# A change to a kernel

A Trainium2 kernel in raw Bass. Each change is traced through the code before it is run; then its result is given, and at the end why.

## The inputs

From the reference program:

~~~python
D_MODEL = 1024
BATCH = 1
SEQ = 1024
DEPTH = 1
CTX_LEN = 256
GRID_W = 64
MIX_WIDTH = D_MODEL
POOL_WIDTH = MIX_WIDTH // 2
POOL_GROUPS = 4
POOL_GROUP_W = POOL_WIDTH // POOL_GROUPS
POOL_WINDOWS = (2, 4, 8, 16)
GLA_WIDTH = MIX_WIDTH - POOL_WIDTH
GLA_HEADS = 4
GLA_DV = GLA_WIDTH // GLA_HEADS
GLA_DK = GLA_DV // 2
GLA_QK = GLA_HEADS * GLA_DK
GATE_RANK = 16
GATE_NORM = 16.0
CHUNK = 32
N_EXPERTS = 16
N_GROUPS = 4
EXPERTS_PER_GROUP = N_EXPERTS // N_GROUPS
TOP_K = 2
D_EXPERT = D_MODEL // 2
MOE_BLOCK = 128
N_MOD = 6
EPS = 1e-6
IN_SPLITS = (POOL_WIDTH, POOL_WIDTH + GLA_QK, POOL_WIDTH + 2 * GLA_QK,
             POOL_WIDTH + 2 * GLA_QK + GLA_WIDTH, POOL_WIDTH + 2 * GLA_QK + 2 * GLA_WIDTH)
IN_WIDTH = IN_SPLITS[-1] + 2 * GATE_RANK
kernel_name = "hybrid_pool_gla_moe_prefix_dit"
_drawn_inputs = setup_inputs
def setup_inputs(seed: int = 0) -> dict:
    key = jax.random.key(seed)
    ks = jax.random.split(key, 22)
    nrm = lambda kk, shape, scale: scale * jax.random.normal(kk, shape, jnp.float32)
    return {
        "x": nrm(ks[0], (BATCH, SEQ, D_MODEL), 1.0),
        "c": nrm(ks[1], (BATCH, D_MODEL), 1.0),
        "ctx": nrm(ks[2], (BATCH, CTX_LEN, D_MODEL), 1.0),
        "c_ctx": nrm(ks[3], (D_MODEL,), 1.0),
        "w_mod": nrm(ks[4], (DEPTH, D_MODEL, N_MOD * D_MODEL), 0.5 * D_MODEL ** -0.5),
        "b_mod": nrm(ks[5], (DEPTH, N_MOD * D_MODEL), 0.02),
        "norm1": 1.0 + nrm(ks[6], (DEPTH, D_MODEL), 0.05),
        "norm2": 1.0 + nrm(ks[7], (DEPTH, D_MODEL), 0.05),
        "w_in": nrm(ks[8], (DEPTH, D_MODEL, IN_WIDTH), D_MODEL ** -0.5),
        "w_gk2": nrm(ks[9], (DEPTH, 2, GATE_RANK, GLA_QK), GATE_RANK ** -0.5),
        "b_gk": nrm(ks[10], (DEPTH, 2, GLA_QK), 0.5),
        "w_pool": nrm(ks[11], (DEPTH, POOL_GROUPS, POOL_GROUP_W, POOL_GROUP_W), POOL_GROUP_W ** -0.5),
        "pool_scale": 1.0 + nrm(ks[12], (DEPTH, POOL_WIDTH), 0.1),
        "gla_gain": 1.0 + nrm(ks[13], (DEPTH, GLA_DV), 0.05),
        "w_out": nrm(ks[14], (DEPTH, MIX_WIDTH, D_MODEL), MIX_WIDTH ** -0.5),
        "w_router": nrm(ks[15], (D_MODEL, N_EXPERTS), D_MODEL ** -0.5),
        "router_bias": nrm(ks[16], (N_EXPERTS,), 0.01),
        "w1": nrm(ks[17], (DEPTH, N_EXPERTS, D_MODEL, D_EXPERT), D_MODEL ** -0.5),
        "w3": nrm(ks[18], (DEPTH, N_EXPERTS, D_MODEL, D_EXPERT), D_MODEL ** -0.5),
        "w2": nrm(ks[19], (DEPTH, N_EXPERTS, D_EXPERT, D_MODEL), D_EXPERT ** -0.5),
        "norm_f": 1.0 + nrm(ks[20], (D_MODEL,), 0.05),
    }
def setup_inputs(seed=0):
    import zlib
    import numpy as np
    out = dict(_drawn_inputs(seed))
    spreads = {}
    factors = {'ctx': 4.025, 'c_ctx': 4.714, 'gla_gain': 3.256}
    for name, (base, spread) in spreads.items():
        noise = np.random.default_rng([zlib.crc32(name.encode()), seed]).standard_normal(out[name].shape)
        drawn = base * np.exp(spread * noise) if base else spread * noise
        out[name] = __import__('jax').numpy.asarray(drawn.astype(out[name].dtype))
    for name, factor in factors.items():
        out[name] = (out[name] * factor).astype(out[name].dtype)
    return out
~~~

## The kernel

This version passes the check below. Parts that the changes do not touch are left out, as marked.

~~~python
from contextlib import ExitStack
import numpy as np
import concourse.bass as bass
from concourse import mybir
F32 = mybir.dt.float32
I32 = mybir.dt.int32
F32R = mybir.dt.float32r
ALU = mybir.AluOpType
ACT = mybir.ActivationFunctionType
AX = mybir.AxisListType
P = 128
D = 1024
KC = D // P
NX = 8
NCT = 2
NT = NX + NCT
# ... lines 17 to 20 left out
WINDOWS = (2, 4, 8, 16)
NG = len(WINDOWS)
HALF = 512
HEADS = 4
DV = 128
# ... lines 26 to 29 left out
COL_U, COL_Q, COL_V, COL_G, COL_R = 0, HALF, HALF + 2 * QK, 2 * HALF + 2 * QK, 3 * HALF + 2 * QK
LAG_L, LAG_C = 15, 17
R_STEPS = {7: (0, 4), 15: (4, 4), 18: (8, 2)}
# ... lines 33 to 38 stand in the diff
NB = MAXB + 1
UNIT = KC * HALF
BIG = 1.0e30
def box_inverse_counts():
    out = np.zeros((NG, GRID_H + GRID_W), np.float32)
# ... lines 44 to 49 left out
def hybrid_block(nc, x, c, ctx_in, c_ctx, w_mod, b_mod, norm1, norm2, w_in, w_gk2, b_gk, w_pool,
                 pool_scale, gla_gain, w_out, w_router, router_bias, w1, w3, w2, norm_f, inv_counts, out):
    with ExitStack() as stack:
        def sb(name, shape, dt=F32):
            return stack.enter_context(nc.sbuf_tensor(name, shape, dt))
        def sem(name):
            return stack.enter_context(nc.semaphore(name))
        ARENA = 49152
        with nc.sbuf_tensor("arena", [P, ARENA], F32) as arena:
            pass
        def at(off, pattern=None, n=None, **dims):
            v = arena[:, off:off + n]
            return v.rearrange(pattern, **dims) if pattern else v
        O_HX = 2 * UNIT
        O_S = O_HX + KC * NT * P
        PART = KC * HC
        O_T = PART
        with nc.sbuf_tensor("low_even", [P, PART], F32R) as low_even, nc.sbuf_tensor("hx_h", [P, NT, KC, P], F32R) as hx_h, \
                nc.sbuf_tensor("hx_l", [P, NT, KC, P], F32R) as hx_l, nc.sbuf_tensor("low_odd", [P, PART], F32R) as low_odd, nc.sbuf_tensor("high", [P, PART], F32R) as high_part:
            pass
        hx = [hx_h, hx_l]
        O_L = O_T + NT * D
        O_ODD = O_T + NT * 2 * D
        raw_part = [at(0, None, PART), at(O_ODD, None, PART)]
        low_part = [low_even, low_odd]
        early_mod = [at(O_T + 4 * D + j * UNIT, "p (k n) -> p k n", UNIT, k=KC) for j in range(4)]
        out_w = [at(h * UNIT, "p (k n) -> p k n", UNIT, k=KC) for h in range(2)]
        with nc.sbuf_tensor("lead_l", [P, O_L], F32), nc.sbuf_tensor("hx_f", [P, NT, KC, P], F32) as hx_f:
            pass
        hx_full = [hx_f[:, t] for t in range(NT)]
        free_h, free_l = O_T + NX * D, O_L + NX * D
        state_in = [at((free_h, free_l)[t // 4] + (t % 4) * HALF, "p (d a n) -> p d a n", HALF, d=2, a=2) for t in range(NX)]
        O_F = O_S + NX * HALF
        O_Q = O_F + 4096
        qdec = at(O_Q, "p (t d a i) -> p t d a i", NX * HALF, t=NX, d=2, a=2)
        O_K = O_Q + NX * HALF
        kdec = at(O_K, "p (t d a i) -> p t d a i", NT * HALF, t=NT, d=2, a=2)
        O_V = O_K + NT * HALF
        vals = at(O_V, "p (t n) -> p t n", NT * HALF, t=NT)
        O_G = O_V + NT * HALF
        gate = at(O_G, "p (t n) -> p t n", NX * HALF, t=NX)
        O_U = O_G + NX * HALF
        uT = at(O_U, "p (g t) -> p g t", NG * NX * P, g=NG)
# ... lines 93 to 99 left out
        with nc.sbuf_tensor("lead_u", [P, O_U], F32), nc.sbuf_tensor("rank_w", [P, KC, RANK2], F32) as w_r:
            pass
        with nc.sbuf_tensor("lead_v1", [P, O_Q + 4 * HALF], F32), nc.sbuf_tensor("high_v1", [P, PART], F32R) as high_v1:
            pass
        with nc.sbuf_tensor("lead_q", [P, O_G], F32), nc.sbuf_tensor("high_q", [P, PART], F32R) as high_q:
# ... lines 105 to 107 left out
        sq0 = at(O_U + 256, None, D)
        small_rows = at(O_U + 1280, None, P)[0:85]
        silu_p = at(O_U + 1408, "p (k n) -> p k n", KC * RANK2, k=KC)
        w_gk = at(O_U + 2304, "p (d n) -> p d n", 2 * QK, d=2)[0:33]
        rT = at(O_U + 2816, None, NT * P)[0:33]
        boxa = at(free_h, "p (r w) -> p r w", 2048, r=32)
        boxb = at(free_l, "p (r w) -> p r w", 2048, r=32)
        smask = at(O_K + NX * HALF, "p (h d n) -> p h d n", 1024, h=2, d=2)
# ... lines 116 to 121 stand in the diff
        hx2 = at(O_F + D, "p (s n) -> p s n", 2 * D, s=2)
        hx2T = at(O_F + 3 * D, None, D)
        cmpb = at(O_G, "p (b e) -> p b e", NB * NE, b=NB)
        slotw = at(O_G + D + 2 * NX * P + 2 * NX * NB, "p (s b) -> p s b", 2 * NX * NB, s=2 * NX)
        with nc.sbuf_tensor("lead_columns", [P, O_G + D], F32), \
                nc.sbuf_tensor("onehot", [P, 2 * NX, P], F32R) as onehot, nc.sbuf_tensor("slotv", [P, 2 * NX, NB], F32R) as slotv:
            pass
# ... lines 129 to 156 left out
        small = sb("small", [P, 85])
# ... lines 158 to 160 left out
        silu_c = sb("silu_c", [P, KC])
# ... lines 162 to 164 left out
        stat = sb("stat", [P, 4 * NT + 8])
        expo = sb("expo", [P, 4])
        dec1 = sb("dec1", [P, NT, 2, 2])
        dec2 = sb("dec2", [P, NT, 2, 2])
        dec = sb("dec", [P, NT, 2, 2])
        state = sb("state", [P, 2, 2, DV])
# ... lines 171 to 173 left out
        wp = sb("wp", [P, NG, P])
        macc = wp[:, :, :].rearrange("p g n -> p (g n)")
        icnt = sb("icnt", [P, NG, GRID_H + GRID_W])
        w_rt = sb("w_rt", [P, KC, NE])
        bias_b = sb("bias_b", [P, NE])
        ps = stack.enter_context(nc.psum_tensor("ps", [P, 8, 512], F32))
        PADS = NX * P
# ... lines 181 to 205 stand in the diff
                return unit.rearrange("p (k n) -> p k n", k=KC)[:, :, k * 256:(k + 1) * 256]
            return unit[:, k * (UNIT // 2):(k + 1) * (UNIT // 2)]
        def link(eng, chain, ins):
            name, count = chain
            count[0] += 1
            ins.then_inc(S[name], 1)
            eng.wait_ge(S[name], count[0])
# ... lines 213 to 273 left out
            else:
                nv += 1
                evac[n] = ("ev_v", nv)
# ... lines 277 to 282 stand in the diff
            return list(zip(fwd, bwd))
        NTE = NX * NE
        rt = {}
        rt_at = O_U
# ... lines 287 to 323 left out
        def _(sp):
            def load_rows(t):
                src = x[0, t * P:(t + 1) * P, :] if t < NX else ctx_in[0, (t - NX) * P:(t - NX + 1) * P, :]
                sp.dma_start(rows[t], src).then_inc(row_loaded[t], 16)
            def load_mod(j):
                sp.dma_start(early_mod[j], wmod_v[:, :, j * HALF:(j + 1) * HALF]).then_inc(mod_loaded[j], 16)
            def load_part(m):
                if m == 2:
                    sp.wait_ge(S["mod_turned"], 1)
                    sp.wait_ge(S["ss_ready"], NT)
                elif m >= 3:
                    sp.wait_ge(S["proj_done"], part_end[m - 2])
                col = parts[m][1]
                sp.dma_start(raw_for(m).rearrange("p (k n) -> p k n", k=KC), win_v[:, :, col:col + HC]).then_inc(part_loaded[m % 2], 16)
            def load_late(q):
                if q >= 2:
                    sp.wait_ge(S["late_used"], q - 1)
                else:
                    sp.wait_ge(S["mod_turned"], 1)
                col, k = (4 + q // 4) * HALF, 2 * (q % 4)
                sp.dma_start(late_in[:, q % 2], wmod_v[:, k:k + 2, col:col + HALF]).then_inc(late_loaded[q % 2], 16)
# ... lines 345 to 352 left out
            for t in range(3, NT):
                if t >= 8:
                    sp.wait_ge(S["turned"], t - 7)
# ... lines 356 to 361 left out
            load_part(5)
            load_part(6)
            load_part(7)
# ... lines 365 to 370 stand in the diff
                    if first and n < 2:
# ... lines 372 to 382 stand in the diff
                    sp.dma_start(raw[:, (n % PLACES) * UNIT:][:, 0:UNIT].rearrange("p (k n) -> p k n", k=k),
                                 w[0, bass.ds(e, 1)].rearrange("o (k p) n -> p (o k) n", p=P)).then_inc(w_loaded[j], 16)
            for e in range(PLACES):
                load_expert(e, e, first=True)
            with sp.Fori(1, NE // PLACES) as group:
                for turn in range(PLACES):
                    load_expert(group * PLACES + turn, turn)
            for done in w_split:
                sp.wait_ge(done, 2 * NE)
            sp.wait_ge(S["moe_done"], 1)
            for t in range(NX):
                sp.dma_start(x2[:, t, :], x_dram[t * P:(t + 1) * P, :]).then_inc(row_loaded[t], 16)
            for t in range(NX):
                sp.wait_ge(S["fout_ready"], t + 1)
                sp.dma_start(out[0, t * P:(t + 1) * P, :], x2[:, t, :]).then_inc(stored[t % 2], 16)
            for par in range(2):
                sp.wait_ge(stored[par], 16 * NX // 2)
        @block.gpsimd
        def _(pool):
# ... lines 402 to 464 left out
            for t in range(NX + 1):
# ... lines 466 to 470 left out
                if t >= 1:
                    u = t - 1
                    pool.wait_ge(S["ss2_ready"], u + 1)
                    link(pool, bc, pool.tensor_scalar(stat[:, NT + u:NT + u + 1], stat[:, u:u + 1], 1.0 / D, EPS, ALU.mult, ALU.add))
                    pool.tensor_tensor(stat[:, 2 * NT + u:2 * NT + u + 1], stat[:, NT + u:NT + u + 1], expo[:, 0:1], ALU.pow)\
                        .then_inc(S["pow2_ready"], 1)
                    pool.wait_ge(S["pow2_ready"], u + 1)
            for par in range(2):
                pool.wait_ge(hx2_stored[par], 16 * NX // 2)
            pool.wait_ge(S["pads_stored"], 16 * 2)
# ... lines 481 to 494 stand in the diff
            gather(0)
            pool.wait_ge(S["table_ready"], 1)
# ... lines 497 to 503 stand in the diff
            pool.wait_ge(S["y_ready"], 4)
            add_rows(0, 0)
            with pool.Fori(0, NB // 2) as pair:
                i = pair * 2
                for s in range(2):
                    with pool.If(i + (s + 1) < nb):
                        b = i + (s + 1)
                        with pool.If(b + 1 < nb):
# ... lines 512 to 518 stand in the diff
            pool.wait_ge(S["y_added"], 16 * nb)
            pool.sem_inc(S["moe_done"], 1)
            for t, n in FIN_GROUPS:
                pool.wait_ge(S["fss_ready"], t + n)
                link(pool, bc, pool.tensor_scalar(stat[:, NT + t:NT + t + n], stat[:, t:t + n], 1.0 / D, EPS, ALU.mult, ALU.add))
                pool.tensor_tensor(stat[:, 2 * NT + t:2 * NT + t + n], stat[:, NT + t:NT + t + n], expo[:, 0:n], ALU.pow)\
                    .then_inc(S["fpow_ready"], n)
        @block.scalar
        def _(act):
            act.dma_start(small_rows[0:8, :], c.rearrange("o (k p) -> (o k) p", p=P)).then_inc(S["small_loaded"], 16)
            act.dma_start(small_rows[8:16, :], c_ctx.rearrange("(k p) -> k p", p=P)).then_inc(S["small_loaded"], 16)
            act.dma_start(small_rows[16:24, :], norm1.rearrange("o (k p) -> (o k) p", p=P)).then_inc(S["small_loaded"], 16)
            act.dma_start(small_rows[24:32, :], norm2.rearrange("o (k p) -> (o k) p", p=P)).then_inc(S["small_loaded"], 16)
            act.dma_start(small_rows[32:80, :], b_mod.rearrange("o (k p) -> (o k) p", p=P)).then_inc(S["small_loaded"], 16)
            act.dma_start(small_rows[80:84, :], pool_scale.rearrange("o (k p) -> (o k) p", p=P)).then_inc(S["small_loaded"], 16)
            act.dma_start(small_rows[84:85, :], gla_gain).then_inc(S["small_loaded"], 16)
            act.wait_ge(S["small_ready"], 1)
# ... lines 536 to 542 stand in the diff
                act.activation(sq0, rows[t], ACT.Square, accum_out=stat[:, t:t + 1])\
                    .then_inc(S["ss_ready"], 1)
                act.wait_ge(S["ss_ready"], t + 1)
            def mod_out(j):
                act.wait_ge(S["mod_used"], j + 1)
                act.activation(mod_rows[:, j * HALF:(j + 1) * HALF], ps[:, 4 + j, :], ACT.Copy).then_inc(S["mod_row"], 1)
            def hx_out(t):
                if t == 0:
                    act.wait_ge(S["mod_ready"], 2)
# ... lines 552 to 557 left out
            def hx_high(t):
                act.wait_ge(S["hx_a"], t + 1)
                act.wait_ge(S["hx_v"], t + 1)
                act.activation(hx_h[:, t], hx_full[t], ACT.Copy).then_inc(S["hx_high"], 1)
            def part_high(m, i):
# ... lines 563 to 565 left out
                act.activation(piece(high_for(m)[:, :], m, i), piece(raw_for(m), m, i), ACT.Copy).then_inc(S["part_high"], 1)
            def ev(n):
                act.wait_ge(S["proj_done"], n + 1)
            def decays(t):
# ... lines 570 to 574 left out
                act.activation(spl[:, t % 4, :], spl[:, t % 4, :], ACT.Exp, scale=-1.0).then_inc(S["lg_exp"], 1)
# ... lines 576 to 635 left out
            for n in range(NT + 1):
                if n < NT:
                    act.wait_ge(S["kt_done"], n + 1)
                    if n >= 1:
                        act.wait_ge(S["kv_done"], n)
                    act.activation(ktok[:, :, :, :].rearrange("p d a n -> p (d a n)"), ps[:, 4, :], ACT.Copy).then_inc(S["kt_ready"], 1)
# ... lines 642 to 649 stand in the diff
            act.dma_start(hx2T, norm2.partition_broadcast(P)).then_inc(S["bcast_loaded"], 16)
            def turned_out(u, h):
                act.wait_ge(S["hx2_turned"], 2 * u + h + 1)
                if h == 0 and u >= 1:
                    act.wait_ge(S["logit_done"], u)
                act.activation(hx2T[:, h * HALF:(h + 1) * HALF], ps[:, 7, :], ACT.Copy).then_inc(S["hx2T_ready"], 1)
            def mixed_pool(g):
                for h in range(2):
# ... lines 658 to 663 stand in the diff
            act.preload_act_table(ACT.Sigmoid)
# ... lines 665 to 672 stand in the diff
                    turned_out(u, 0)
                if t < NX:
                    for h in range(2):
                        act.wait_ge(S["o_done"], t + 1)
                        act.activation(sqg[:, h, :], ps[:, 2 + h, 0:256], ACT.Square).then_inc(S["osq_ready"], 1)
# ... lines 678 to 702 stand in the diff
            def high(j, base, k):
                act.activation(half_of(j, w_hi[j][:, :], k), half_of(j, raw[:, bass.ds(base, UNIT)], k), ACT.Copy).then_inc(w_high[j], 1)
            for j in range(3):
                act.wait_ge(w_loaded[j], 16)
                for k in range(2):
                    high(j, j * UNIT, k)
            act.wait_ge(S["table_ready"], 1)
            nb = act.value_load(tabs[0:1, T_NB:T_NB + 1], min_val=1, max_val=MAXB)
            def turn_out(b):
                act.wait_ge(S["x_turned"], b + 1)
                act.activation(xTh[:, :], ps[:, 0:2, :].rearrange("p h n -> p (h n)"), ACT.Copy).then_inc(S["xh_ready"], 1)
            def gate_up(b):
                act.wait_ge(S["l1a"], b + 1)
                act.activation(hsil, ps[:, 2, :], ACT.Silu).then_inc(S["silu_done"], 1)
            def hidden_high(b, k):
                act.wait_ge(S["htb" if k else "hta"], b + 1)
                act.activation(hTh[:, k * 256:(k + 1) * 256], ps[:, 5, k * 256:(k + 1) * 256], ACT.Copy)\
                    .then_inc(S["hTh_b" if k else "hTh_a"], 1)
            def arrived(j, e):
                act.wait_ge(w_loaded[j], 16 * e + 32)
                act.sem_inc(S["load_seen"], 1)
            act.preload_act_table(ACT.Silu)
            turn_out(0)
            with act.Fori(0, NB // 2) as pair:
                i = pair * 2
                for s in range(2):
                    with act.If(i + s < nb):
                        b = i + s
                        e, word = entry(act, b)
                        with act.If(word > NE - 1):
                            place = [place_of(e, j) for j in range(3)]
                            arrived(0, e)
                            act.wait_ge(S["l1a_half"], b + 1)
                            act.sem_inc(S["load_seen"], 1)
# ... lines 737 to 740 left out
                            act.wait_ge(S["l1b"], b + 1)
                            act.sem_inc(S["load_seen"], 1)
# ... lines 743 to 745 left out
                            act.sem_inc(S["load_seen"], 1)
# ... lines 747 to 751 left out
                            act.sem_inc(S["load_seen"], 1)
                            high(2, place[2] * UNIT, 0)
                            act.wait_ge(S["l2_done"], b + 1)
                            act.sem_inc(S["load_seen"], 1)
# ... lines 756 to 762 left out
            act.wait_ge(S["moe_done"], 1)
            act.dma_start(nfb, norm_f.rearrange("(o n) -> o n", o=1).partition_broadcast(P)).then_inc(S["nf_loaded"], 16)
            for t in range(NX):
                act.wait_ge(row_loaded[t], 48)
                if t >= 1:
                    act.wait_ge(S["fss_ready"], t)
                act.activation(sqf, x2[:, t, :], ACT.Square, accum_out=stat[:, t:t + 1]).then_inc(S["fss_ready"], 1)
        @block.vector
        def _(dve):
            dve.memset(silu_p, 0.0).then_inc(S["pads_ready"], 1)
            dve.wait_ge(S["small_turned"], 1)
            dve.tensor_copy(small[:, :], ps[:, 7, 0:85]).then_inc(S["small_ready"], 1)
            dve.wait_ge(S["consts"], 2)
            dve.tensor_reduce(sel[:, :], ident[:, :].rearrange("p (g w) -> p w g", g=4)[:, 0:2, :], AX.X, ALU.add).then_inc(S["pads_ready"], 1)
# ... lines 777 to 787 left out
            def hx_low(t):
                dve.wait_ge(S["hx_high"], t + 1)
                dve.tensor_tensor(hx_l[:, t], hx_full[t], hx_h[:, t].bitcast(F32), ALU.subtract).then_inc(S["hx_low"], 1)
            def part_low(m, i):
                dve.wait_ge(S["part_high"], 2 * m + i + 1)
                dve.tensor_tensor(piece(low_part[m % 2][:, :], m, i), piece(raw_for(m), m, i),
                                  piece(high_for(m)[:, :], m, i).bitcast(F32), ALU.subtract).then_inc(S["part_split"], 1)
            scale_rows(0)
            scale_rows(1)
            dve.wait_ge(S["mod_turned"], 1)
            b_cols = small[:, 32:80].rearrange("p (s k) -> p s k", s=N_MOD)
            for w in range(2):
                dve.tensor_tensor(mod[:, 0:2, :, w], ps[:, 4, 0:32].rearrange("p (s k w) -> p s k w", s=2, w=2)[:, :, :, w],
                                  b_cols[:, 0:2, :], ALU.add).then_inc(S["mod_added"], 1)
            dve.wait_ge(S["mod_added"], 2)
            for w in range(2):
# ... lines 804 to 810 stand in the diff
            part_low(0, 1)
            hx_out(1)
            hx_low(1)
# ... lines 814 to 816 left out
            sc = ("s_chain", [0])
            mc = ("m_chain", [0])
            def late_sum(q):
# ... lines 820 to 832 left out
                dve.sem_inc(S["late_used"], 1)
                if part == 3:
                    dve.sem_inc(S["macc_ready"], 1)
            def late_row(i):
# ... lines 837 to 840 left out
                dve.tensor_tensor(mrow, ps[0:1, 7, :], bmod_row, ALU.add).then_inc(S["mrow_ready"], 1)
# ... lines 842 to 847 left out
            def softplus(t):
                dve.wait_ge(S["lg_ln"], t + 1)
                dve.scalar_tensor_tensor(out=spl[:, t % 4, :], in0=ps[:, 2 + t % 2, :], scalar=0.0, in1=spl[:, t % 4, :],
                                         op0=ALU.min, op1=ALU.subtract).then_inc(S["sp_ready"], 1)
# ... lines 852 to 937 left out
            for _ in pooling:
                pass
            dve.wait_ge(S["mrow_stored"], 16 * 8)
            link(dve, sc, dve.tensor_tensor(dec[:, :, :, :].rearrange("p t d a -> p (t d a)"), dec1[:, :, :, :].rearrange("p t d a -> p (t d a)"),
                                            dec2[:, :, :, :].rearrange("p t d a -> p (t d a)"), ALU.mult))
            for n, tt in enumerate(steps()):
                if n >= 1:
                    dve.wait_ge(S["state_step"], n)
                for d in range(2):
# ... lines 947 to 954 stand in the diff
                            ins = dve.tensor_scalar(state[:, d, a, :], state[:, d, a, :], dec[:, tt[d], d, a:a + 1], None, ALU.mult)
                    link(dve, sc, ins)
                dve.wait_ge(S["kv_done"], n + 1)
                for d in range(2):
                    t = tt[d]
                    for a in range(2):
                        kv = ps[:, 5, (2 * d + a) * P:(2 * d + a + 1) * P]
                        if n >= 1:
                            ins = dve.scalar_tensor_tensor(out=state[:, d, a, :], in0=kv, scalar=dec2[:, t, d, a:a + 1],
                                                           in1=state[:, d, a, :], op0=ALU.mult, op1=ALU.add)
                        else:
                            ins = dve.tensor_scalar(state[:, d, a, :], kv, dec2[:, t, d, a:a + 1], None, ALU.mult)
                ins.then_inc(S["state_step"], 1)
            def residual(u, h):
                cols = slice(h * HALF, (h + 1) * HALF)
# ... lines 970 to 978 stand in the diff
                        dve.tensor_tensor(smask[:, h].rearrange("p d (a i) -> p d a i", a=2), ps[:, h, :].rearrange("p (d a i) -> p d a i", d=2, a=2),
                                          mask[:, :, :].unsqueeze(2).broadcast_to([P, 2, 2, P]), ALU.mult).then_inc(S["sc_masked"], 1)
                    dve.wait_ge(S["sc_masked"], 2 * t + 2)
# ... lines 982 to 987 stand in the diff
                        link(dve, sc, dve.scalar_tensor_tensor(out=a2b, in0=a2b, scalar=1.0, in1=hx2T, op0=ALU.add, op1=ALU.mult))
                    dve.wait_ge(row_loaded[u], 32)
                    if u >= 2:
# ... lines 991 to 996 stand in the diff
                    dve.wait_ge(S["opow_ready"], t + 1)
                    if t >= 1:
                        dve.wait_ge(S["ot_done"], t)
                    on = onorm.rearrange("p (a h n) -> p a h n", a=2, h=2)
                    for h in range(2):
                        dve.tensor_tensor(on[:, :, h, :], ps[:, 2 + h, 0:256].rearrange("p (a n) -> p a n", a=2),
# ... lines 1003 to 1012 stand in the diff
            rc = ("r_chain", [0])
            v = lambda ins: link(dve, rc, ins)
            R = rt
            dve.wait_ge(S["y_done"], 2 * NX)
# ... lines 1017 to 1020 left out
            dve.wait_ge(S["rl_out"], NX)
# ... lines 1022 to 1049 left out
            dve.sem_inc(S["route_ready"], 1)
# ... lines 1051 to 1097 left out
            dve.sem_inc(S["slots_done"], 1)
            dve.wait_ge(S["rank_done"], 2)
            v(dve.tensor_scalar(pad_row[:, :], ps[:, 6, 256:256 + NB], 0.0, place_p[:, 0:1], ALU.is_ge, ALU.mult))
            dve.scalar_tensor_tensor(out=slot_tok[:, 0:NB], in0=ps[:, 6, 256:256 + NB], scalar=float(PADS), in1=pad_row[:, :],
                                     op0=ALU.add, op1=ALU.add).then_inc(S["tok_table"], 1)
            tables()
            dve.sem_inc(S["table_ready"], 1)
# ... lines 1105 to 1108 left out
            for par in range(2):
                dve.wait_ge(hx2_stored[par], 16 * NX // 2)
            dve.wait_ge(w_high[1], 1)
            dve.tensor_tensor(half_of(1, w3l[:, :], 0), half_of(1, raw[:, UNIT:2 * UNIT], 0), half_of(1, w3h[:, :], 0).bitcast(F32), ALU.subtract)\
# ... lines 1113 to 1116 left out
            def turn_out(b):
                dve.wait_ge(S["xh_ready"], b + 1)
                dve.tensor_tensor(xTl[:, :], ps[:, 0:2, :].rearrange("p h n -> p (h n)"), xTh[:, :].bitcast(F32), ALU.subtract)\
# ... lines 1120 to 1126 stand in the diff
                if k == 0:
                    dve.wait_ge(S["silu_done"], b + 1)
                dve.wait_ge(S["l1c" if k else "l1b"], b + 1)
                dve.tensor_tensor(hid[:, k * 256:(k + 1) * 256], hsil[:, k * 256:(k + 1) * 256], ps[:, 3 + k, 0:256], ALU.mult)\
                    .then_inc(S["hid_b" if k else "hid_a"], 1)
            def hidden_low(b, k):
                cols = slice(k * 256, (k + 1) * 256)
# ... lines 1134 to 1136 left out
            def weigh(b, s, pair):
                dve.wait_ge(S["l2_done"], b + 1)
                dve.wait_ge(S["y_free"], b + 1)
                for h in range(2):
                    cols = slice(h * HALF, (h + 1) * HALF)
                    dve.scalar_tensor_tensor(out=ysb[:, s, cols], in0=ps[:, 6 + h, :], scalar=slot_w[:, bass.ds(b, 1)],
                                             in1=g2b[:, cols], op0=ALU.mult, op1=ALU.mult).then_inc(S["y_ready"], 1)
# ... lines 1144 to 1181 left out
        def _(pe):
# ... lines 1183 to 1329 left out
            def mix_pooled(g):
# ... lines 1331 to 1333 left out
                for h in range(2):
                    if g >= 1:
                        pe.wait_ge(S["mixp_ready"], 2 * (g - 1) + h + 1)
# ... lines 1337 to 1363 left out
            def turn_outputs(t):
                pe.wait_ge(S["og_ready"], t + 1)
                if t >= 1:
                    pe.wait_ge(S["mixg_ready"], t)
                for h in range(HEADS):
                    ins = pe.transpose(ps[:, 4, h * P:(h + 1) * P], onorm[:, h * DV:(h + 1) * DV], ident[:, :])
# ... lines 1370 to 1385 stand in the diff
                    pe.wait_ge(S["hx2_ready"], u + 1)
                    if u >= 1:
                        pe.wait_ge(S["rl_out"], u)
                else:
                    pe.wait_ge(S["hx2T_ready"], 2 * u + 1)
                for k in range(4):
                    ins = pe.transpose(ps[:, 7, k * P:(k + 1) * P], hx2[:, u % 2, (4 * h + k) * P:(4 * h + k + 1) * P], ident[:, :])
                ins.then_inc(S["hx2_turned"], 1)
            def router(u):
                pe.wait_ge(S["hx2T_ready"], 2 * u + 2)
# ... lines 1396 to 1398 left out
                ins.then_inc(S["logit_done"], 1)
# ... lines 1400 to 1422 left out
            pe.wait_ge(S["rl_out"], NX)
# ... lines 1424 to 1440 left out
            pe.sem_inc(S["y_ready"], 2)
# ... lines 1442 to 1518 left out
~~~

## The check

Each version is built for the chip and then run in the instruction-level simulator with its race detector on. The run must end, and the outputs must be finite and agree with the reference within bounds. A version can fail by a data race, a semaphore race, a deadlock, NaN or inf, wrong values, a read of memory that it has not written, or a refusal by the build. The simulator fills memory that was never written with NaN and refuses most reads of bytes that still belong to an earlier tile.

## Change 1, to the kernel above

~~~diff
--- before.py
+++ after.py
@@ -33,6 +33,7 @@
 HC = HALF // 2
 QUARTERS = ([4 + q for q in range(16)] + [20 + q // 2 for q in range(16)])
 MID = P // 2
+GT = 3
 NE = 16
 NGR = 4
 MAXB = 31
@@ -116,6 +117,33 @@
         ssum = at(O_V + NX * HALF, "p (h n) -> p h n", HALF, h=2)
         onorm = at(O_V + NX * HALF + HALF, None, HALF)
         x2 = at(O_L, "p (t n) -> p t n", NX * D, t=NX)
+        x2_of = [at(O_L + (t % 2) * D, None, D) for t in range(NX)]
+        with nc.sbuf_tensor("wo_l", [P, 2, KC, HALF], F32R) as wo_l:
+            pass
+        with nc.sbuf_tensor("wo_f", [P, 2, KC, HALF], F32) as wo_f:
+            pass
+        with nc.sbuf_tensor("lead_uf", [P, O_U], F32), nc.sbuf_tensor("u_f", [P, NG, NX * P], F32) as u_f:
+            pass
+        with nc.sbuf_tensor("lead_uh", [P, O_L + 2 * D], F32), nc.sbuf_tensor("u_h", [P, NG, NX * P], F32R) as u_h, \
+                nc.sbuf_tensor("wo_hu", [P, NG, HALF], F32R) as wo_hu:
+            pass
+        with nc.sbuf_tensor("lead_sh", [P, free_h], F32), nc.sbuf_tensor("wo_hs", [P, GT, HALF], F32R) as wo_hs:
+            pass
+        with nc.sbuf_tensor("lead_qh", [P, O_Q], F32), nc.sbuf_tensor("wo_hq", [P, GT, HALF], F32R) as wo_hq:
+            pass
+        with nc.sbuf_tensor("lead_kh", [P, O_K], F32), nc.sbuf_tensor("wo_hk", [P, GT, HALF], F32R) as wo_hk, \
+                nc.sbuf_tensor("g_h", [P, NX - GT, HALF], F32R) as g_h:
+            pass
+        with nc.sbuf_tensor("lead_vh", [P, O_V], F32), nc.sbuf_tensor("wo_hv", [P, GT, HALF], F32R) as wo_hv:
+            pass
+        with nc.sbuf_tensor("lead_gl", [P, O_G], F32), nc.sbuf_tensor("g_l", [P, NX, HALF], F32R) as g_l, \
+                nc.sbuf_tensor("u_l", [P, NG, NX * P], F32R) as u_l:
+            pass
+        def wo_high(h, k):
+            if h == 0 and k < NG:
+                return wo_hu[:, k, :]
+            dead = 0 if k < NG else 1 + h
+            return (wo_hq, wo_hk, wo_hv, wo_hs)[k % NG][:, dead, :]
         g1b, a2b = (at(O_HX + i * D, None, D) for i in range(2))
         assert O_L == O_HX + UNIT
         s2b = at(O_F, None, D)
@@ -181,25 +209,25 @@
         hx_dram = nc.dram_tensor("hx_rows", [PADS + P, D], F32).ap()
         x_dram = nc.dram_tensor("x_rows", [PADS + P, D], F32).ap()
         m_dram = nc.dram_tensor("mod_rows_dram", [8, HALF], F32).ap()
-        names = """consts pads_ready silu_copied small_loaded small_turned small_ready silu_ready mod_used mod_row mod_turned mod_added mod_ready
+        names = """consts pads_ready small_loaded small_turned small_ready silu_ready mod_used mod_row mod_turned mod_added mod_ready
             late_used macc_ready mrow_done mrow_ready m_chain bmod_loaded mrow_stored bcast_loaded g2_loaded nf_loaded
             ss_ready pow_ready scaled turned hx_a hx_v hx_high hx_low part_high part_split half_used wp_loaded
             rw_loaded gk_loaded r_done rT_ready lg_done lg_abs lg_exp lg_ln sp_ready cum_done cum_read
             proj_done ev_a ev_v pool_w_loaded
-            kt_done kt_ready kv_done state_step state_saved s_chain
+            kt_done kt_ready kv_done state_step s_chain
             sc_done sc_masked s_summed o_done osq_ready oss_ready opow_ready on_ready og_ready ot_done mixg_ready
             box_chain pooled mixp_done mixp_ready
-            y_done gated x2_ready ss2_ready pow2_ready hx2_ready hx2_turned hx2T_ready logit_done rl_out
+            u_high u_split wo_high wo_split g_high g_split y_done gated x2_ready ss2_ready pow2_ready hx2_ready hx2_turned hx2T_ready logit_done rl_out
             r_chain route_ready rank_done slots_done tok_table table_ready
-            tok_ready tok_seen dst_ready dst_seen high_seen split_seen load_seen gathered x_turned xh_ready xT_ready l1a_half l1a l1b l1c silu_done hid_a hid_b hta htb
+            tok_ready dst_ready load_seen gathered x_turned xh_ready xT_ready l1a_half l1a l1b l1c silu_done hid_a hid_b hta htb
             hTh_a hTh_b hT_a hT_b
-            l2_half l2_done pads_stored x2_stored y_ready y_added y_free moe_done
+            l2_half l2_done pads_stored y_ready y_added y_free moe_done
             fss_ready fpow_ready fout_ready""".split()
         S = {n: sem(n) for n in names}
         row_loaded = [sem(f"row_loaded{t}") for t in range(NT)]
         mod_loaded = [sem(f"mod_loaded{j}") for j in range(4)]
         part_loaded, late_loaded, out_loaded = ([sem(f"{n}{i}") for i in range(2)] for n in ("part_loaded", "late_loaded", "out_loaded"))
-        hx2_stored, stored = ([sem(f"{n}{i}") for i in range(2)] for n in ("hx2_stored", "stored"))
+        hx2_stored, x2_stored, stored = ([sem(f"{n}{i}") for i in range(2)] for n in ("hx2_stored", "x2_stored", "stored"))
         w_loaded, w_high, w_split = ([sem(f"{n}_{w}") for w in ("w1", "w3", "w2")] for n in ("w_loaded", "w_high", "w_split"))
         def half_of(j, unit, k):
             if j == 1:
@@ -277,6 +305,8 @@
         def evacuated(g):
             s, v = evac[group_no[g]]
             return S[s], v
+        def wo_count(h, k):
+            return 2 + (k + 1 if k < NG else (1 + h) * NG + k - NG + 1)
         def steps():
             fwd = [NX, NX + 1] + list(range(NX))
             bwd = [NX + 1, NX] + list(range(NX - 1, -1, -1))
@@ -365,6 +395,12 @@
             for h in range(2):
                 sp.wait_ge(S["proj_done"], group_no[("g", 1, 1 + 4 * h)] + 1)
                 sp.dma_start(out_w[h], wout_v[:, :, h * HALF:(h + 1) * HALF]).then_inc(out_loaded[h], 16)
+            for t in range(2, NX):
+                sp.wait_ge(x2_stored[t % 2], 16 * (t // 2))
+                sp.wait_ge(S["hx2_ready"], t - 1)
+                if t == 2:
+                    sp.wait_ge(S["pads_stored"], 16 * 2)
+                sp.dma_start(x2_of[t], x[0, t * P:(t + 1) * P, :]).then_inc(row_loaded[t], 16)
             def load_expert(e, turn, first=False):
                 for j, w in enumerate((w1, w3, w2)):
                     n = 3 * turn + j
@@ -372,11 +408,12 @@
                         sp.wait_ge(S["y_done"], 2 * (NX - 1) + j + 1)
                     elif first and n == 2:
                         sp.wait_ge(S["pads_stored"], 16 * 2)
-                        sp.wait_ge(S["x2_stored"], 16 * NX)
+                        for par in range(2):
+                            sp.wait_ge(x2_stored[par], 16 * NX // 2)
                         sp.wait_ge(S["hx2_ready"], NX)
                     elif not (first and n == 3):
                         sp.wait_ge(w_split[(j + 2) % 3], 2 * e - (2 if j == 0 else 0))
-                        sp.sem_inc(S["split_seen"], 1)
+                        sp.sem_inc(S["load_seen"], 1)
                     if not (first and turn == 0):
                         sp.wait_ge(w_loaded[j], 16 * e)
                     k = KC if j < 2 else 4
@@ -481,14 +518,14 @@
             def gather(b):
                 pool.tensor_copy(block_tok[:, :], slot_tok[:, bass.ds(b, 1)]).then_inc(S["tok_ready"], 1)
                 pool.wait_ge(S["tok_ready"], b + 1)
-                pool.sem_inc(S["tok_seen"], 1)
+                pool.sem_inc(S["load_seen"], 1)
                 pool.indirect_dma_start(out=xg, out_offset=None, in_=hx_dram,
                                         in_offset=bass.IndirectOffsetOnAxis(ap=block_tok[:, :], axis=0))\
                     .then_inc(S["gathered"], 16)
             def add_rows(b, s):
                 pool.tensor_copy(block_dst[:, :], slot_tok[:, bass.ds(b, 1)]).then_inc(S["dst_ready"], 1)
                 pool.wait_ge(S["dst_ready"], b + 1)
-                pool.sem_inc(S["dst_seen"], 1)
+                pool.sem_inc(S["load_seen"], 1)
                 pool.indirect_dma_start(out=x_dram, out_offset=bass.IndirectOffsetOnAxis(ap=block_dst[:, :], axis=0),
                                         in_=ysb[:, s, :], in_offset=None, compute_op=ALU.add).then_inc(S["y_added"], 16)
             pool.wait_ge(S["tok_table"], 1)
@@ -497,7 +534,8 @@
             nb = pool.value_load(tabs[0:1, T_NB:T_NB + 1], min_val=1, max_val=MAXB)
             pool.wait_ge(S["x_turned"], 1)
             gather(1)
-            pool.wait_ge(S["x2_stored"], 16 * NX)
+            for par in range(2):
+                pool.wait_ge(x2_stored[par], 16 * NX // 2)
             pool.sem_inc(S["y_free"], 2)
             pool.wait_ge(S["x_turned"], 2)
             gather(2)
@@ -512,7 +550,7 @@
                             pool.wait_ge(S["x_turned"], b + 2)
                             gather(b + 2)
                         pool.wait_ge(S["y_ready"], 2 * i + (2 * s + 6))
-                        pool.sem_inc(S["dst_seen"], 1)
+                        pool.sem_inc(S["load_seen"], 1)
                         pool.wait_ge(S["y_added"], 16 * b)
                         pool.sem_inc(S["y_free"], 1)
                         add_rows(b, 1 - s)
@@ -536,7 +574,7 @@
             act.wait_ge(S["pads_ready"], 1)
             act.activation(silu_p[:, :, 0:2], small[:, 0:16].rearrange("p (w k) -> p k w", w=2), ACT.Silu)\
                 .then_inc(S["silu_ready"], 1)
-            act.activation(silu_c[:, :], small[:, 0:8], ACT.Silu).then_inc(S["silu_copied"], 1)
+            act.activation(silu_c[:, :], small[:, 0:8], ACT.Silu).then_inc(S["silu_ready"], 1)
             act.preload_act_table_set("natural_log_exp_and_others")
             def square(t):
                 act.wait_ge(row_loaded[t], 16)
@@ -642,8 +680,8 @@
                 if 1 <= n <= NX:
                     evacuate(group_no[("g", 1, n - 1)])
             act.wait_ge(S["proj_done"], len(groups))
-            for t in range(NX):
-                act.dma_start(x2[:, t, :], x[0, t * P:(t + 1) * P, :]).then_inc(row_loaded[t], 16)
+            for t in range(2):
+                act.dma_start(x2_of[t], x[0, t * P:(t + 1) * P, :]).then_inc(row_loaded[t], 16)
             for first, dst in ((0, g1b), (4, a2b), (2, s2b)):
                 act.dma_start(dst, m_dram[first:first + 2, :].rearrange("(o k) p -> o (k p)", o=1).partition_broadcast(P))\
                     .then_inc(S["bcast_loaded"], 16)
@@ -658,6 +696,13 @@
                     act.wait_ge(S["mixp_done"], 2 * g + h + 1)
                     act.activation(uT[:, g, h * HALF:(h + 1) * HALF], ps[:, 5 + h, :], ACT.Copy,
                                    scale=small[:, 80 + g:81 + g]).then_inc(S["mixp_ready"], 1)
+            def pooled_high(g):
+                act.wait_ge(S["mixp_ready"], 2 * g + 2)
+                act.activation(u_h[:, g, :], uT[:, g, :], ACT.Copy).then_inc(S["u_high"], 1)
+            def wo_pair_high(k):
+                act.activation(wo_hu[:, k:k + 2, :], out_w[0][:, k:k + 2, :], ACT.Copy).then_inc(S["wo_high"], 1)
+            def wo_row_high(h, k):
+                act.activation(wo_high(h, k), out_w[h][:, k, :], ACT.Copy).then_inc(S["wo_high"], 1)
             def scores_out(u):
                 act.wait_ge(S["logit_done"], u + 1)
                 act.activation(score[:, u, :], ps[:, 7, 0:NE], ACT.Sigmoid).then_inc(S["rl_out"], 1)
@@ -665,8 +710,13 @@
             for t in range(NX + 2):
                 u = t - 2
                 if t == 0:
+                    act.wait_ge(out_loaded[0], 16)
+                    wo_pair_high(0)
+                    wo_pair_high(2)
                     mixed_pool(0)
                     mixed_pool(1)
+                    pooled_high(0)
+                    pooled_high(1)
                 if t >= 2:
                     act.wait_ge(S["hx2_ready"], u + 1)
                     act.dma_start(hx_dram[u * P:(u + 1) * P, :], hx2[:, u % 2, :]).then_inc(hx2_stored[u % 2], 16)
@@ -678,25 +728,38 @@
                 if t == 0:
                     mixed_pool(2)
                     mixed_pool(3)
+                    pooled_high(2)
+                    pooled_high(3)
                 if t >= 2:
                     turned_out(u, 1)
                 if t < NX:
                     act.wait_ge(S["ot_done"], t + 1)
                     act.activation(gate[:, t, :], ps[:, 4, :], ACT.Copy, scale=small[:, 84:85]).then_inc(S["mixg_ready"], 1)
+                    if t >= GT:
+                        act.wait_ge(S["mixg_ready"], t + 1)
+                        act.activation(g_h[:, t - GT, :], gate[:, t, :], ACT.Copy).then_inc(S["g_high"], 1)
+                    if t == 0:
+                        act.wait_ge(out_loaded[1], 16)
+                        for k in range(NG):
+                            wo_row_high(1, k)
+                    elif t < GT:
+                        for k in range(NG, KC):
+                            wo_row_high(t - 1, k)
                 if 1 <= t <= NX:
                     w = t - 1
                     act.wait_ge(S["x2_ready"], 2 * (w + 1))
                     if w >= 2:
                         act.wait_ge(hx2_stored[w % 2], 16 * (w // 2))
-                    act.activation(hx2[:, w % 2, :], x2[:, w, :], ACT.Square, accum_out=stat[:, w:w + 1]).then_inc(S["ss2_ready"], 1)
+                    act.activation(hx2[:, w % 2, :], x2_of[w], ACT.Square, accum_out=stat[:, w:w + 1]).then_inc(S["ss2_ready"], 1)
                     if w == 0:
                         for spare in (x_dram, hx_dram):
-                            act.dma_start(spare[PADS:PADS + P, :], x2[:, w, :]).then_inc(S["pads_stored"], 16)
-                    act.dma_start(x_dram[w * P:(w + 1) * P, :], x2[:, w, :]).then_inc(S["x2_stored"], 16)
+                            act.dma_start(spare[PADS:PADS + P, :], x2_of[w]).then_inc(S["pads_stored"], 16)
+                    act.dma_start(x_dram[w * P:(w + 1) * P, :], x2_of[w]).then_inc(x2_stored[w % 2], 16)
                 if t >= 2:
                     scores_out(u)
             act.wait_ge(S["rl_out"], NX)
-            act.wait_ge(S["x2_stored"], 16 * NX)
+            for par in range(2):
+                act.wait_ge(x2_stored[par], 16 * NX // 2)
             act.wait_ge(S["hx2_ready"], NX)
             act.dma_start(g2b, m_dram[6:8, :].rearrange("(o k) p -> o (k p)", o=1).partition_broadcast(P))\
                 .then_inc(S["g2_loaded"], 16)
@@ -804,7 +867,7 @@
                 dve.scalar_tensor_tensor(out=a1[:, :, w], in0=mod[:, 1, :, w], scalar=1.0, in1=small[:, 16:24],
                                          op0=ALU.add, op1=ALU.mult).then_inc(S["mod_ready"], 1)
             dve.wait_ge(S["mod_ready"], 2)
-            dve.wait_ge(S["silu_copied"], 1)
+            dve.wait_ge(S["silu_ready"], 2)
             hx_out(0)
             part_low(0, 0)
             hx_low(0)
@@ -947,8 +1010,7 @@
                     t = tt[d]
                     for a in range(2):
                         if n >= NCT:
-                            ins = dve.tensor_scalar(state_in[t][:, d, a, :], state[:, d, a, :], dec1[:, t, d, a:a + 1], None, ALU.mult)
-                            ins.then_inc(S["state_saved"], 1)
+                            dve.tensor_scalar(state_in[t][:, d, a, :], state[:, d, a, :], dec1[:, t, d, a:a + 1], None, ALU.mult)
                 if n >= 1:
                     for d in range(2):
                         for a in range(2):
@@ -970,9 +1032,22 @@
                 dve.wait_ge(S["y_done"], 2 * u + h + 1)
                 dve.tensor_tensor(hx2[:, u % 2, cols], ps[:, 5 + h, :], g1b[:, cols], ALU.mult).then_inc(S["gated"], 1)
                 dve.wait_ge(S["gated"], 2 * u + h + 1)
-                dve.tensor_tensor(x2[:, u, cols], x2[:, u, cols], hx2[:, u % 2, cols], ALU.add).then_inc(S["x2_ready"], 1)
+                dve.tensor_tensor(x2_of[u][:, cols], x2_of[u][:, cols], hx2[:, u % 2, cols], ALU.add).then_inc(S["x2_ready"], 1)
+            def pooled_low(g):
+                dve.wait_ge(S["u_high"], g + 1)
+                dve.tensor_tensor(u_l[:, g, :], u_f[:, g, :], u_h[:, g, :].bitcast(F32), ALU.subtract).then_inc(S["u_split"], 1)
+            def wo_pair_low(k):
+                dve.wait_ge(S["wo_high"], k // 2 + 1)
+                dve.tensor_tensor(wo_l[:, 0, k:k + 2, :], wo_f[:, 0, k:k + 2, :], wo_hu[:, k:k + 2, :].bitcast(F32), ALU.subtract)\
+                    .then_inc(S["wo_split"], 1)
+            def wo_row_low(h, k):
+                dve.wait_ge(S["wo_high"], wo_count(h, k))
+                dve.tensor_tensor(wo_l[:, h, k, :], wo_f[:, h, k, :], wo_high(h, k).bitcast(F32), ALU.subtract).then_inc(S["wo_split"], 1)
             for t in range(NX + 1):
                 u = t - 1
+                if GT <= u:
+                    dve.wait_ge(S["g_high"], u - GT + 1)
+                    dve.tensor_tensor(g_l[:, u, :], gate[:, u, :], g_h[:, u - GT, :].bitcast(F32), ALU.subtract).then_inc(S["g_split"], 1)
                 if t < NX:
                     dve.wait_ge(S["sc_done"], t + 1)
                     for h in range(2):
@@ -982,6 +1057,14 @@
                     if t >= 1:
                         dve.wait_ge(S["o_done"], t)
                     dve.tensor_tensor(ssum, smask[:, :, 0, :], smask[:, :, 1, :], ALU.add).then_inc(S["s_summed"], 1)
+                if t == 0:
+                    wo_pair_low(0)
+                    wo_pair_low(2)
+                    pooled_low(0)
+                    pooled_low(1)
+                if t == 1:
+                    for k in range(NG):
+                        wo_row_low(1, k)
                 if t >= 1:
                     if u == 0:
                         dve.wait_ge(S["bcast_loaded"], 64)
@@ -991,6 +1074,9 @@
                         dve.wait_ge(hx2_stored[u % 2], 16 * (u // 2))
                         dve.wait_ge(S["hx2_turned"], 2 * (u - 1))
                     residual(u, 0)
+                    if u == GT - 1:
+                        for k in range(NG, KC):
+                            wo_row_low(0, k)
                 if t < NX:
                     dve.wait_ge(S["osq_ready"], 2 * t + 2)
                     dve.tensor_reduce(ost[:, 0:4], sqg.rearrange("p h (a n) -> p (h a) n", a=2), AX.X, ALU.add).then_inc(S["oss_ready"], 1)
@@ -1003,10 +1089,16 @@
                                           ost[:, 8 + 2 * h:10 + 2 * h].unsqueeze(2).broadcast_to([P, 2, DV]), ALU.mult).then_inc(S["on_ready"], 1)
                     dve.wait_ge(S["on_ready"], 2 * t + 2)
                     dve.tensor_tensor(onorm, onorm, gate[:, t, :], ALU.mult).then_inc(S["og_ready"], 1)
+                if t == 0:
+                    pooled_low(2)
+                    pooled_low(3)
                 if t >= 1:
                     residual(u, 1)
+                    if u == GT - 1:
+                        for k in range(NG, KC):
+                            wo_row_low(1, k)
                     dve.wait_ge(S["pow2_ready"], u + 1)
-                    link(dve, sc, dve.scalar_tensor_tensor(out=hx2[:, u % 2, :], in0=x2[:, u, :], scalar=stat[:, 2 * NT + u:2 * NT + u + 1],
+                    link(dve, sc, dve.scalar_tensor_tensor(out=hx2[:, u % 2, :], in0=x2_of[u], scalar=stat[:, 2 * NT + u:2 * NT + u + 1],
                                                            in1=a2b, op0=ALU.mult, op1=ALU.mult))
                     dve.tensor_tensor(hx2[:, u % 2, :], hx2[:, u % 2, :], s2b, ALU.add).then_inc(S["hx2_ready"], 1)
             dve.wait_ge(S["consts"], 26)
@@ -1120,7 +1212,7 @@
                     .then_inc(S["xT_ready"], 1)
             def low(j, base, e, k):
                 dve.wait_ge(w_high[j], 2 * e + (k + 1))
-                dve.sem_inc(S["high_seen"], 1)
+                dve.sem_inc(S["load_seen"], 1)
                 dve.tensor_tensor(half_of(j, w_lo[j][:, :], k), half_of(j, raw[:, bass.ds(base, UNIT)], k),
                                   half_of(j, w_hi[j][:, :], k).bitcast(F32), ALU.subtract).then_inc(w_split[j], 1)
             def hidden(b, k):
@@ -1370,16 +1462,33 @@
                 ins.then_inc(S["ot_done"], 1)
             def project_out(t, h):
                 pe.wait_ge(out_loaded[h], 16)
-                w = out_w[h]
-                if h == 0:
-                    pe.wait_ge(S["mixg_ready"], t + 1)
-                    if t == 0:
-                        pe.wait_ge(S["mixp_ready"], 2 * NG)
                 if t >= 1:
                     pe.wait_ge(S["gated"], 2 * (t - 1) + h + 1)
-                for k in range(KC):
-                    m = uT[:, k, t * P:(t + 1) * P] if k < NG else gate[:, t, (k - NG) * P:(k - NG + 1) * P]
-                    ins = pe.matmul(ps[:, 5 + h, :], m, w[:, k, :], start=(k == 0), stop=(k == KC - 1))
+                if t == 0:
+                    if h == 0:
+                        pe.wait_ge(S["u_split"], NG)
+                    pe.wait_ge(S["wo_split"], wo_count(1, NG - 1) if h else 2)
+                for k in range(NG):
+                    m_hi, m_lo = (u_[:, k, t * P:(t + 1) * P] for u_ in (u_h, u_l))
+                    pe.matmul(ps[:, 5 + h, :], m_hi, wo_high(h, k), start=(k == 0), stop=False)
+                    pe.matmul(ps[:, 5 + h, :], m_hi, wo_l[:, h, k, :], start=False, stop=False)
+                    pe.matmul(ps[:, 5 + h, :], m_lo, wo_high(h, k), start=False, stop=False)
+                if t < GT:
+                    if h == 0:
+                        pe.wait_ge(S["mixg_ready"], t + 1)
+                    for k in range(NG, KC):
+                        ins = pe.matmul(ps[:, 5 + h, :], gate[:, t, (k - NG) * P:(k - NG + 1) * P], out_w[h][:, k, :],
+                                        start=False, stop=(k == KC - 1))
+                else:
+                    if h == 0:
+                        pe.wait_ge(S["g_split"], t - GT + 1)
+                    if t == GT:
+                        pe.wait_ge(S["wo_split"], wo_count(h, KC - 1))
+                    for k in range(NG, KC):
+                        cols = slice((k - NG) * P, (k - NG + 1) * P)
+                        pe.matmul(ps[:, 5 + h, :], g_h[:, t - GT, cols], wo_high(h, k), start=False, stop=False)
+                        pe.matmul(ps[:, 5 + h, :], g_h[:, t - GT, cols], wo_l[:, h, k, :], start=False, stop=False)
+                        ins = pe.matmul(ps[:, 5 + h, :], g_l[:, t, cols], wo_high(h, k), start=False, stop=(k == KC - 1))
                 ins.then_inc(S["y_done"], 1)
             def turn_normed(u, h):
                 if h == 0:
~~~

### Trace

1. The diff, in order.
   - `GT = 3` is new.
   - Arena aliases: `x2_of` (two slots), `wo_l`/`wo_f`, `u_f`, `u_h`, `wo_hu`, `wo_hs`, `wo_hq`, `wo_hk`, `g_h`, `wo_hv`, `g_l`, `u_l`, and `wo_high(h, k)`.
   - Semaphores: `silu_copied`, `state_saved` and four `*_seen` names go. Six split semaphores come, and `x2_stored` becomes two.
   - `wo_count` is new.
   - SP: x2 loads for t = 2..7 and new expert waits.
   - Pool: `load_seen` and the `x2_stored` pair.
   - ACT: high parts of `uT`, `out_w` and `gate`. DVE: low parts, written in place.
   - PE: `project_out` uses three F32R products, with fp32 kept for gate rows at t < 3. It uses banks 5 and 6.

2. Offsets in fp32 columns. UNIT = 4096, PART = O_T = 2048, O_HX = 8192, O_L = 12288, O_S = 18432, O_F = 22528, O_Q = 26624, O_K = 30720, O_V = 35840, O_G = 40960, O_U = 45056, free_h = 10240, free_l = 20480.
   - `wo_l` 0..8192 lies exactly on `out_w`.
   - `x2_of` 12288..14336, `u_h` 14336..18432, `wo_hu` 18432..20480.
   - `wo_hs` 10240..11776, on `state_in[0..2]`.
   - `wo_hq`, `wo_hk` and `wo_hv` lie on tiles 0..2 of `qdec`, `kdec` and `vals`.
   - `g_h` 32256..34816 lies on `kdec[3..7]` and ends where `smask` (34816) starts.
   - `g_l` lies on `gate`. `u_l` lies on `uT` and ends at 49152, the arena's end.
   - `u_h` and `wo_hu` cover what x2 tiles 2..7 held. All the rest covers tiles that were live at t = 0, so unseen scratch in use then should not be under them.

3. Are `u_h` and `wo_hu` written over live `hx_l`? ACT passes `act.wait_ge(S["proj_done"], len(groups))` first, the line that also guarded the old x2 loads into the same columns. Closed.

4. Does `wo_high` match the counts? ACT makes two pairs (1, 2), then at t=0 rows (1,0..3) giving 3..6, at t=1 rows (0,4..7) giving 7..10, and at t=2 rows (1,4..7) giving 11..14. `wo_count(1,0)`=3, `wo_count(1,3)`=6, `wo_count(0,4)`=2+4+0+1=7, `wo_count(0,7)`=10, `wo_count(1,7)`=14. DVE's `wo_split` order is pairs, (1,0..3), (0,4..7), (1,4..7), the same numbering. PE waits 2, 6, 10 and 14, each the right one.

5. Are the places dead when ACT overwrites them? `dead` is 0 for h=1, k<4, written at t=0 after `ot_done` ≥ 1. It is 1 at t=1 after `ot_done` ≥ 2, and 2 at t=2 after 3. The transpose of tile t follows `og_ready`, which follows the squares of tile t's outputs, so the matmuls reading `qdec[t]`, `kdec[t]`, `vals[t]` and `state_in[t]` are finished. `g_h[t-3]` overwrites `kdec[t]` after `ot_done` ≥ t+1, and tile t+1's scores read another slot.

6. Does DVE overwrite raw `out_w` rows that fp32 matmuls still need? PE reads `out_w[h][:, k, :]`, k ≥ 4, for t = 0..2. `wo_row_low(0, k)` stands after `residual(2, 0)`, which waits `y_done` ≥ 5, the end of t=2, h=0. `wo_row_low(1, k)` stands after `residual(2, 1)`, `y_done` ≥ 6. ACT's reads precede through `wo_high`. Rows k<4 are never read raw by PE. In-place subtraction has equal source and destination addresses, so a shifted overlap does not arise.

7. `uT` and `gate` in place. `pooled_low(g)` waits `u_high` ≥ g+1, which follows both `mixp_ready` for g. `g_l[u]` waits `g_high` ≥ u-2, while `gate[u]` was multiplied into `onorm` an iteration earlier. PE reads `gate[t]` raw only for t<3, and `g_l` only for t≥3.

8. PE used to wait `mixp_ready` ≥ 8 before starting banks 5 and 6. Is that lost? `u_split` ≥ 4 implies `u_high` 4, hence `mixp_ready` 8, so ACT's reads are over. Later tiles still wait `gated`. For each bank, `start=(k == 0)` is only on the first of the three products, and the fp32 rows continue with `start=False`. The PSUM group stays single, and F32R operands are paired with F32R.

9. x2 through two slots. t=2: SP waits `x2_stored[0]` ≥ 16, `hx2_ready` ≥ 1 and `pads_stored` ≥ 32. The DMA reads are then landed. The square is done through `ss2_ready`→`pow2_ready`→`hx2_ready`, as is DVE's last read. t=4: 32 and 3. t=7: `x2_stored[1]` ≥ 48 and `hx2_ready` ≥ 6. DVE waits `row_loaded[u]` ≥ 32 before `residual(u, 0)`. One store per parity is in flight, so the fill problem of two DMAs sharing a semaphore, as the Trainium skill describes in "DMA: Bandwidth & Descriptors", does not arise. Totals are 4·16 = 64 = `16 * NX // 2`.

10. Expert loads. n=0 and n=1 overwrite `wo_l` halves after `y_done` 15 and 16. n=2 covers 8192..12288 including `wo_hs`, after `hx2_ready` 8, hence after `y_done` 16. n=3 covers `x2_of` and part of `u_h`, behind the same SP waits. ACT's `high` follows its own `hx2_ready` wait, and DVE's routing follows `y_done` 16.

11. Deadlock? DVE at t=0 needs `u_high` 2 after it has given `s_summed`. ACT gives it after groups 0 and 1, whose turn is unchanged. `pooled_low(2)` and `(3)` stand after `og_ready`. DVE gives rows (1,0..3) at t=1, after `sc_done` ≥ 2, so PE must issue scores of tile 1 before `project_out(0, 1)`. PE's loop is left out, though DVE's order (scores, `residual(u,0)`, norm, `residual(u,1)`) fits such an interleaving. DVE's `g_high` wait at t=4 needs ACT's trip 3, whose needs come from PE's trip 3 and DVE's earlier trips: no cycle in the printed lines.

12. Semaphores. `silu_ready` 1 and 2 both come from ACT in queue order, the wait of 2 is the later one, and the Trainium skill's PSUM page calls ScalarE's queue strict FIFO. `load_seen` now rises on several engines, but no printed line waits on it. `state_saved` had no printed waiter; the consumer of `state_in` is left out. The saves precede, on DVE, the instruction that raises `state_step`. The names now count 120 plus 35 in lists, 155, one more than before and under the 256 of the hardware; any reserve of the builder is not shown.

13. Values. hi·hi + hi·lo + lo·hi drops only lo·lo, as the kernel's earlier split parts do. `wo_high(h,k)` names the same place for writer, subtractor and PE.

14. Weighing. No fault is found in the printed lines. The riskiest access is the in-place `wo_l` rows k ≥ 4 over raw weights, closed by `residual(2, h)`'s `y_done` wait. What is left is PE's unseen loop order, and hidden uses of removed names. The forecast is a pass.

Verdict before the run: it passes the check (chance of passing: 80 in 100).

### Result

The version read memory that it had not written, or went out of bounds.

~~~text
RuntimeError: Attempt to read data for sbuf tensor wo_f (id: 21) accessed memory that's potentially conflicting with
  - arena (line 59, 
~~~

## Trying a fix

The message refuses a read through `wo_f` (id 21) because its bytes conflict with `arena`; "line 59" belongs to `arena`, and the text is cut there. SP fills `out_w[h]`, a view of `arena`, by DMA. `wo_f` covers the same columns 0..8192, but nothing writes through it. Its first read is in `wo_pair_low(0)`, so the change's `wo_f[:, 0, k:k + 2, :]` sets the fault off; `wo_row_low` repeats it. `pooled_low` has the same slip: `mixed_pool` writes `uT`, also in `arena`, while the subtraction reads `u_f`. Each read needs the tensor that wrote the bytes. Reading `out_w` and `uT` suffices, as `part_low` reads `raw_for(m)` and `g_l` reads `gate`; redirecting the writers would touch more lines. Both unused aliases then go.

~~~diff
--- before.py
+++ after.py
@@ -120,8 +120,4 @@
         x2_of = [at(O_L + (t % 2) * D, None, D) for t in range(NX)]
         with nc.sbuf_tensor("wo_l", [P, 2, KC, HALF], F32R) as wo_l:
-            pass
-        with nc.sbuf_tensor("wo_f", [P, 2, KC, HALF], F32) as wo_f:
-            pass
-        with nc.sbuf_tensor("lead_uf", [P, O_U], F32), nc.sbuf_tensor("u_f", [P, NG, NX * P], F32) as u_f:
             pass
         with nc.sbuf_tensor("lead_uh", [P, O_L + 2 * D], F32), nc.sbuf_tensor("u_h", [P, NG, NX * P], F32R) as u_h, \
@@ -1036,12 +1032,12 @@
             def pooled_low(g):
                 dve.wait_ge(S["u_high"], g + 1)
-                dve.tensor_tensor(u_l[:, g, :], u_f[:, g, :], u_h[:, g, :].bitcast(F32), ALU.subtract).then_inc(S["u_split"], 1)
+                dve.tensor_tensor(u_l[:, g, :], uT[:, g, :], u_h[:, g, :].bitcast(F32), ALU.subtract).then_inc(S["u_split"], 1)
             def wo_pair_low(k):
                 dve.wait_ge(S["wo_high"], k // 2 + 1)
-                dve.tensor_tensor(wo_l[:, 0, k:k + 2, :], wo_f[:, 0, k:k + 2, :], wo_hu[:, k:k + 2, :].bitcast(F32), ALU.subtract)\
+                dve.tensor_tensor(wo_l[:, 0, k:k + 2, :], out_w[0][:, k:k + 2, :], wo_hu[:, k:k + 2, :].bitcast(F32), ALU.subtract)\
                     .then_inc(S["wo_split"], 1)
             def wo_row_low(h, k):
                 dve.wait_ge(S["wo_high"], wo_count(h, k))
-                dve.tensor_tensor(wo_l[:, h, k, :], wo_f[:, h, k, :], wo_high(h, k).bitcast(F32), ALU.subtract).then_inc(S["wo_split"], 1)
+                dve.tensor_tensor(wo_l[:, h, k, :], out_w[h][:, k, :], wo_high(h, k).bitcast(F32), ALU.subtract).then_inc(S["wo_split"], 1)
             for t in range(NX + 1):
                 u = t - 1
~~~

The three subtractions now read through `arena`, which the DMA and ScalarE wrote, at the same addresses and shapes, so the refusal should go. Counts and waits stay, and dropping the aliases adds no space. The first fault stopped the run early, so a later one may have been hidden: unseen scratch under the new places, or the loop order of PE. The precedent of `part_low` makes a pass likely. Chance of passing: 82 in 100.

The patched version was refused by the build.

~~~text
DOES NOT COMPILE: (TensorTensor: I-2401)Source Kernel "kernel:"File "kernel.py",line 1037 [INTERNAL_ERROR] [NCC_IBIR228] State buffer allocation failed: total size of tensors that need to be allocated in state buffer to execute I-2401 exceeds state buffer per-partition capacity.
Total accessed bytes per partition: 237576
Tensor details:
arena: 196608 Bytes per Partition and total of: 25165824 Bytes in SB
wo_hu: 8192 Bytes per Partition and total of: 1048576 Bytes in SB
wo_l: 32768 Bytes per Partition and total of: 4194304 Bytes in SB
SB partition size: 229376
[cut]
~~~

### A second try, on top of the first

The first try named the fault rightly, but its patch fell short: the build counts each whole tensor that one instruction touches. In `wo_pair_low`, `arena` 196608, `wo_l` 32768 and `wo_hu` 8192 give 237568 of the reported 237576 bytes, above 229376. Each `wo_row_low` would give 235520, and `pooled_low` 229376 before any extra. The patch's reads through `out_w` and `uT` brought `arena` in. So the writers must use the smaller aliases too. `out_w` becomes two tensors, `wo_f0` and `wo_f1`, for DMA, ScalarE, PE and DVE alike; a single `wo_f` beside `gate` in the fp32 matmul would again total 229376, while a half gives 212992. `u_f` returns, written by `mixed_pool` and read by both split steps. `g_l` stays at 223232. The message's end is cut.

~~~diff
--- before.py
+++ after.py
@@ -75,5 +75,7 @@
         low_part = [low_even, low_odd]
         early_mod = [at(O_T + 4 * D + j * UNIT, "p (k n) -> p k n", UNIT, k=KC) for j in range(4)]
-        out_w = [at(h * UNIT, "p (k n) -> p k n", UNIT, k=KC) for h in range(2)]
+        with nc.sbuf_tensor("wo_f0", [P, KC, HALF], F32) as wo_f0, nc.sbuf_tensor("wo_f1", [P, KC, HALF], F32) as wo_f1:
+            pass
+        out_w = [wo_f0[:, :, :], wo_f1[:, :, :]]
         with nc.sbuf_tensor("lead_l", [P, O_L], F32), nc.sbuf_tensor("hx_f", [P, NT, KC, P], F32) as hx_f:
             pass
@@ -120,4 +122,6 @@
         x2_of = [at(O_L + (t % 2) * D, None, D) for t in range(NX)]
         with nc.sbuf_tensor("wo_l", [P, 2, KC, HALF], F32R) as wo_l:
+            pass
+        with nc.sbuf_tensor("lead_uf", [P, O_U], F32), nc.sbuf_tensor("u_f", [P, NG, NX * P], F32) as u_f:
             pass
         with nc.sbuf_tensor("lead_uh", [P, O_L + 2 * D], F32), nc.sbuf_tensor("u_h", [P, NG, NX * P], F32R) as u_h, \
@@ -691,9 +695,9 @@
                 for h in range(2):
                     act.wait_ge(S["mixp_done"], 2 * g + h + 1)
-                    act.activation(uT[:, g, h * HALF:(h + 1) * HALF], ps[:, 5 + h, :], ACT.Copy,
+                    act.activation(u_f[:, g, h * HALF:(h + 1) * HALF], ps[:, 5 + h, :], ACT.Copy,
                                    scale=small[:, 80 + g:81 + g]).then_inc(S["mixp_ready"], 1)
             def pooled_high(g):
                 act.wait_ge(S["mixp_ready"], 2 * g + 2)
-                act.activation(u_h[:, g, :], uT[:, g, :], ACT.Copy).then_inc(S["u_high"], 1)
+                act.activation(u_h[:, g, :], u_f[:, g, :], ACT.Copy).then_inc(S["u_high"], 1)
             def wo_pair_high(k):
                 act.activation(wo_hu[:, k:k + 2, :], out_w[0][:, k:k + 2, :], ACT.Copy).then_inc(S["wo_high"], 1)
@@ -1032,5 +1036,5 @@
             def pooled_low(g):
                 dve.wait_ge(S["u_high"], g + 1)
-                dve.tensor_tensor(u_l[:, g, :], uT[:, g, :], u_h[:, g, :].bitcast(F32), ALU.subtract).then_inc(S["u_split"], 1)
+                dve.tensor_tensor(u_l[:, g, :], u_f[:, g, :], u_h[:, g, :].bitcast(F32), ALU.subtract).then_inc(S["u_split"], 1)
             def wo_pair_low(k):
                 dve.wait_ge(S["wo_high"], k // 2 + 1)
~~~

Every printed read of the output weights and of the mixed pool rows now goes through the tensor that wrote those bytes, and the subtractions no longer touch `arena`; the largest stays at 57344 bytes. Addresses, counts and waits are unchanged. A left-out line that reads `uT` after `mixed_pool` would now be refused, though the printed readers are all moved. A race hidden so far is the other risk; a pass is likely. Chance of passing: 84 in 100.

The patched version passed the check.

The pass confirms the writers' names and the smaller tensors together; on a chip the patched version was not run. The patch only quiets the check: by the printed code the program does the same work on the same bytes in the same order. It adds no wait and gives up nothing of the change. "the subtractions no longer touch `arena`" is true only of `wo_pair_low`, `wo_row_low` and `pooled_low`: `g_l` still reads `gate`, at 223232 bytes, so 57344 is not the overall maximum. No run reports the `u_f` mismatch, which is inferred from the same rule, and none tests the `wo_f0`/`wo_f1` split alone.

## Why change 1 failed

One rule decides why change 1 failed, and a second why the first try's patch did. By the check's own statement, the simulator refuses most reads of bytes that still belong to an earlier tile; as the message and the pass bear out, ownership goes by the tensor that last wrote them, not by address. Before the change, the output weights and the pooled rows were written and read through the same views, `out_w` and `uT`, so the rule was met.

The second rule is the build's. Change 1 met it, since it was built before the simulator refused it, and the first try's patch broke it: the tensors that one instruction names are summed at their full size, even where they overlap or only a slice is used. Moving the writers to small aliases meets both rules.

Each new alias starts where the view it replaces starts, and no wait changes. So the first failure is the checker's objection only: by the printed code the chip's bytes and order would be the same (not run).

On a chip. Only the checker objects to this; by the code and the pages no harm to the result on a chip follows (not run).

The trace in hindsight. Step 6 was the place: it asked whether DVE overwrites raw rows too early, but never which name `wo_row_low` and `wo_pair_low` read. Step 2 had set down that "`wo_l` 0..8192 lies exactly on `out_w`" and listed no writer for `wo_f`. Step 7 passed over the second case: it closed `pooled_low` on `u_high` without asking through which name the rows were written. Step 13 compared writer and readers for `wo_high(h,k)`, rightly, but did not do so for the raw weights. Step 14 is the false one: a fault did stand in the printed lines, and what was left was not only PE's loop order and hidden uses of removed names.

The older `part_low` shows the consistent form: it reads `raw_for(m)`, through which `load_part` fills the bytes. No step weighed the size of the tensors that one instruction names, which the first try's patch then ran into.

Recounted, the column offsets, the `wo_count` values and the 155 semaphores stand.

To carry over. When a change adds an SBUF tensor that aliases existing bytes, list for each read the tensor through which its bytes were last written; for most reads, equal address and correct waits do not satisfy this simulator when the two tensors differ, while two views of one tensor, such as `x2` and `x2_of`, count as the same. Before renaming a read, also add up the full sizes of the tensors that its instruction names.
